# A change to a kernel

A Trainium2 kernel in raw Bass. Each change is traced through the code before it is run; then its result is given, and at the end why.

## The inputs

From the reference program:

~~~python
D_MODEL = 2048
BATCH = 1
SEQ = 256
DEPTH = 2
N_MIXERS = 2
N_POOL_LAYERS = (DEPTH + 1) // 2
N_DSA_LAYERS = DEPTH // 2
POOL_WINDOWS = (2, 4, 8, 16)
N_POOL_GROUPS = 4
POOL_GROUP = D_MODEL // N_POOL_GROUPS
HEAD_DIM = 128
N_HEADS = D_MODEL // HEAD_DIM
N_KV_HEADS = 4
KV_GROUP = N_HEADS // N_KV_HEADS
IDX_HEADS = 16
IDX_DIM = 128
INDEX_TOPK = 256
Q_BLOCK = 128
ROPE_THETA = 500000.0
ROT_DIM = HEAD_DIM // 4
Q_COLS = N_HEADS * HEAD_DIM
K_COLS = N_KV_HEADS * HEAD_DIM
V_COLS = N_KV_HEADS * HEAD_DIM
IQ_COLS = IDX_HEADS * IDX_DIM
IK_COLS = IDX_DIM
IW_COLS = IDX_HEADS
DSA_IN = Q_COLS + K_COLS + V_COLS + IQ_COLS + IK_COLS + IW_COLS
N_MEM = 256
XATTN_HEADS = 4
XATTN_DIM = 128
XATTN_WIDTH = XATTN_HEADS * XATTN_DIM
D_FF = ((8 * D_MODEL + 3 * 256 - 1) // (3 * 256)) * 256
NORM_EPS = 1e-6
kernel_name = "hybrid_pool_dsa_memxattn_block"
_drawn_inputs = setup_inputs
def setup_inputs(seed: int = 0) -> dict:
    key = jax.random.key(seed)
    ks = jax.random.split(key, 16)
    f32 = jnp.float32
    D = D_MODEL
    x = jax.random.normal(ks[0], (BATCH, SEQ, D), f32)
    mem = jax.random.normal(ks[1], (BATCH, N_MEM, D), f32)
    offset = jax.random.randint(ks[2], (BATCH, 1), 0, 4096, dtype=jnp.int32)
    positions = (offset + jnp.arange(SEQ, dtype=jnp.int32)[None, :]).astype(jnp.int32)
    norm_gains = 1.0 + 0.02 * jax.random.normal(ks[3], (DEPTH, 6, D), f32)
    mem_norm = 1.0 + 0.02 * jax.random.normal(ks[4], (D,), f32)
    pool_w = jax.random.normal(ks[5], (N_POOL_LAYERS, N_POOL_GROUPS, POOL_GROUP, POOL_GROUP), f32) * POOL_GROUP ** -0.5
    pool_scale = 1.0 + 0.02 * jax.random.normal(ks[6], (N_POOL_LAYERS, D), f32)
    dsa_w_in = jax.random.normal(ks[7], (N_DSA_LAYERS, D, DSA_IN), f32) * D ** -0.5
    dsa_w_out = jax.random.normal(ks[8], (N_DSA_LAYERS, Q_COLS, D), f32) * Q_COLS ** -0.5
    xattn_wq = jax.random.normal(ks[9], (DEPTH, D, XATTN_WIDTH), f32) * D ** -0.5
    xattn_wkv = jax.random.normal(ks[10], (DEPTH, D, 2 * XATTN_WIDTH), f32) * D ** -0.5
    xattn_wo = jax.random.normal(ks[11], (DEPTH, XATTN_WIDTH, D), f32) * XATTN_WIDTH ** -0.5
    ffn_w_gate_up = jax.random.normal(ks[12], (DEPTH, D, 2 * D_FF), f32) * D ** -0.5
    ffn_w_down = jax.random.normal(ks[13], (DEPTH, D_FF, D), f32) * D_FF ** -0.5
    return {"x": x, "mem": mem, "positions": positions, "norm_gains": norm_gains,
            "mem_norm": mem_norm, "pool_w": pool_w, "pool_scale": pool_scale,
            "dsa_w_in": dsa_w_in, "dsa_w_out": dsa_w_out, "xattn_wq": xattn_wq,
            "xattn_wkv": xattn_wkv, "xattn_wo": xattn_wo,
            "ffn_w_gate_up": ffn_w_gate_up, "ffn_w_down": ffn_w_down}
def setup_inputs(seed=0):
    import zlib
    import numpy as np
    out = dict(_drawn_inputs(seed))
    spreads = {}
    factors = {}
    for name, (base, spread) in spreads.items():
        noise = np.random.default_rng([zlib.crc32(name.encode()), seed]).standard_normal(out[name].shape)
        drawn = base * np.exp(spread * noise) if base else spread * noise
        out[name] = __import__('jax').numpy.asarray(drawn.astype(out[name].dtype))
    for name, factor in factors.items():
        out[name] = (out[name] * factor).astype(out[name].dtype)
    return out
~~~

## The kernel

This version passes the check below. Parts that the changes do not touch are left out, as marked.

~~~python
import numpy as np
import concourse.bass as bass
from concourse import mybir
from contextlib import ExitStack
F32 = mybir.dt.float32
F32R = mybir.dt.float32r
I32 = mybir.dt.int32
ALU = mybir.AluOpType
ACT = mybir.ActivationFunctionType
AX_X = mybir.AxisListType.X
P = 128
T = 256
HALVES = T // P
D = 2048
C = D // P
D_FF = 5632
CF = D_FF // P
LAYERS = 2
POOL_WINDOWS = (2, 4, 8, 16)
REACH = P + max(POOL_WINDOWS)
HEADS, KV_HEADS, IDX_HEADS, X_HEADS = 16, 4, 16, 4
# ... lines 22 to 24 left out
SCALE = float(P) ** -0.5
# ... lines 26 to 31 left out
AHEAD = 4
LAG = 1
MEM_PARTS = C // 2
BANKS = 4
FULL = C // 2
PAIR = 2
DOWN = CF // 2
GLU_GROUPS = D_FF // (2 * P)
OUT_GROUPS = C // BANKS
IDX_UNITS = C // 4
UNITS = (4 * FULL + OUT_GROUPS * PAIR + LAYERS * (FULL + OUT_GROUPS * PAIR + GLU_GROUPS * FULL + OUT_GROUPS * DOWN)
         + IDX_UNITS + 10 * FULL + OUT_GROUPS * FULL)
N_GAINS = 6 * LAYERS + 2
MEM_GAIN, POOL_SCALE = 6 * LAYERS, 6 * LAYERS + 1
# ... lines 46 to 54 left out
class Plan:
    def __init__(self):
        self.place, self.start, self.end, self.units, self.norm = {}, {}, {}, 0, {}
        self.in_set, self.last, self.pending, self.sum_before = [0, 0], 1, {}, {}
# ... lines 59 to 61 left out
        self.group(("mem_keys", 0), FULL)
        self.sum_squares("mem")
        self.turn(("means", 0))
        self.group(("mem_values", 0), FULL)
        self.turn(("means", 1))
        for g in range(OUT_GROUPS):
            self.group(("pool", g), PAIR)
        self.group(("mem_values", 1), FULL)
        self.sum_squares("mixed0")
        self.group(("cross_q", 0), FULL)
        self.sum_squares("before_cross0")
        self.group(("mem_keys", 1), FULL)
        self.cross(0)
        self.ffn(0)
        self.group("idx", IDX_UNITS)
        self.sum_squares("before_mix1")
        for name in SPARSE:
            self.group(name, FULL)
            for _, turn in BESIDE.get(name, ()):
                self.turn(turn, beside=True)
        for g in range(1, OUT_GROUPS):
            self.group(("att_out", g), FULL)
        self.sum_squares("mixed1")
        self.group(("cross_q", 1), FULL)
# ... lines 86 to 88 left out
        assert self.units == UNITS
    def _put(self, name, beside=False):
        which = 1 - self.last
        self.place[name] = which, self.in_set[which]
# ... lines 93 to 96 left out
        if self.last in self.pending:
            self.sum_before[name] = self.pending.pop(self.last)
    def group(self, name, units):
# ... lines 100 to 102 left out
        self.end[name] = self.units
# ... lines 104 to 107 left out
    def sum_squares(self, name):
        self.norm[name] = 1 - self.last, len(self.norm)
        self.set_before[name] = self.in_set[1 - self.last]
        self.pending[1 - self.last] = name
    def cross(self, l):
        self._put(("cross", l), beside=l == 0)
        for g in range(OUT_GROUPS):
            self.group(("cross_out", l, g), PAIR)
        self.sum_squares(f"crossed{l}")
    def ffn(self, l):
        self.group(("glu", l, 0), FULL)
        self.sum_squares(f"before_ffn{l}")
        for g in range(1, GLU_GROUPS):
            self.group(("glu", l, g), FULL)
        for g in range(OUT_GROUPS):
            self.group(("down", l, g), DOWN)
        self.sum_squares(f"ffn{l}")
SPARSE = tuple(("iq", g) for g in range(4)) + ("keys", "values") + tuple(("q", g) for g in range(4)) + (("att_out", 0),)
BESIDE = {
    ("iq", 0): ((4, ("weights", 0)),),
    ("iq", 1): ((5, ("logits", 0)),), ("iq", 2): ((5, ("logits", 1)),), ("iq", 3): ((5, ("logits", 2)),),
    "keys": ((5, ("logits", 3)),), ("q", 1): ((5, ("scores", 0)),),
# ... lines 130 to 133 left out
SUMS = ("mem", "before_cross0", "before_ffn0", "before_mix1", "before_cross1", "before_ffn1")
ROW_SUMS = ("mem", "before_ffn0", "before_mix1", "before_ffn1", "mixed0", "crossed0", "ffn0", "mixed1", "crossed1", "ffn1")
TOKEN_SUMS = ("mem", "before_cross0", "before_mix1", "before_cross1")
Y_ADDED = OUT_GROUPS - 1
Y_SQUARED = OUT_GROUPS - 1 + BANKS
# ... lines 139 to 141 left out
MIXED = ("mixed0", "crossed0", "ffn0", "mixed1", "crossed1", "ffn1")
# ... lines 143 to 148 left out
def hybrid_trunk(nc, xT, x_tokens, memT, positions, averages, vectors, constants, weights, outT, kv_store):
    plan = Plan()
    place_of, start, end, norm = plan.place, plan.start, plan.end, plan.norm
    ctx = ExitStack()
    with ctx:
        at = [(nc.sbuf_base + 31) // 32 * 32]
        def place(name, shape, dt, offset=None):
            size = int(np.prod(shape[1:])) * 4
            if offset is None:
                offset = at[0]
                at[0] += (size + 31) // 32 * 32
            return nc.alloc_sbuf_tensor_at(name, shape, dt, offset=offset)
        def sem(name):
            return ctx.enter_context(nc.semaphore(name))
        K = 1024
        h = place("h", [P, C, T], F32)
        x_at = at[0]
        X = place("X", [P, C, 2 * T], F32R)
# ... lines 167 to 177 left out
        vec = place("vec", [P, N_GAINS, C], F32)
# ... lines 179 to 181 left out
        rstd_pre = place("rstd_pre", [P, T + HALVES], F32)
        rstd_mem = place("rstd_mem", [P, T + HALVES], F32)
        hsum = place("hsum", [P, T], F32)
        cos = place("cos", [ROT, T], F32)
# ... lines 186 to 192 stand in the diff
        total = place("total", [P, 8], F32)
        rtotal = place("rtotal", [P, 8], F32)
        top8 = place("top8", [P, HALVES, 8], F32)
# ... lines 196 to 199 left out
        y_mix = place("y_mix", [P, C, T], F32, base + 64 * K)
        y_ffn = place("y_ffn", [P, C, T], F32, x_at + 16 * K)
        kv = place("kv", [P, 2, BANKS, T], F32, base + 80 * K)
        XM = place("XM", [P, C, 2 * T], F32R, base)
        kv1 = place("kv1", [P, 2, BANKS, T], F32, base + 32 * K)
        average = place("average", [P, len(POOL_WINDOWS), REACH + P], F32, base + 40 * K)
        mem = place("mem", [P, C, T], F32, base + 48 * K)
# ... lines 207 to 216 left out
        keys = place("keys", [P, KV_HEADS, T], F32, base + 8 * K)
# ... lines 218 to 228 left out
        ps = ctx.enter_context(nc.psum_tensor("ps", [P, 2 * BANKS, 2 * T], F32))
# ... lines 230 to 238 left out
        def over(row, n):
            return row.unsqueeze(1).to_broadcast([row.shape[0], n, T])
# ... lines 241 to 253 left out
        std_ready = sem("std_ready")
# ... lines 255 to 265 left out
        npeak_ready = sem("npeak_ready")
# ... lines 267 to 273 left out
        rstd_ready = sem("rstd_ready")
# ... lines 275 to 295 left out
        def filled(eng, name):
            if name in end:
                eng.wait_ge(units_used, end[name])
            else:
                eng.wait_ge(psum_filled, plan.filled[name])
# ... lines 301 to 306 left out
        def _(sp):
# ... lines 308 to 318 left out
            with sp.Fori(1, UNITS // RING - 1) as i:
# ... lines 320 to 322 left out
            for n in range(4):
                sp.wait_ge(h_ready, C * (len(MIXED) - 1) + 4 * n + 4)
# ... lines 325 to 327 left out
        def _(pool):
            def add_square(n, c):
                pool.wait_ge(h_squared, C * n + c + 1)
                if c == 0:
                    nc.gpsimd.tensor_copy(hsum[:, :], sq[:, 0, :]).then_inc(h_added, 1)
                else:
                    pool.wait_ge(h_added, C * n + c)
                    nc.gpsimd.tensor_tensor(hsum[:, :], hsum[:, :], sq[:, c % BANKS, :], ALU.add).then_inc(h_added, 1)
            for c in range(C):
                add_square(0, c)
            for m, name in enumerate(MIXED):
                pool.wait_ge(rstd_ready, norm[name][1] + 1)
                y = y_ffn if name.startswith("ffn") else y_mix
                for c in range(DVE_SCALES, C + DVE_SCALES + POOL_LEAD):
                    if c < C:
                        nc.gpsimd.tensor_tensor(y[:, c, :], y[:, c, :], rstd_post[:, :], ALU.mult).then_inc(y_scaled, 1)
                    done = c - DVE_SCALES - POOL_LEAD
                    if m + 1 < len(SUMS) and done >= 0:
                        if done == 0:
                            pool.wait_ge(ss_ready, norm[SUMS[m]][1] + 1)
                        add_square(m + 1, done)
        @block.scalar
        def _(act):
            seen = Seen(act)
            split = [0]
# ... lines 353 to 360 left out
            def split_until(n):
                while split[0] < min(n, UNITS):
                    split_hi(split[0] // RING * RING, split[0] % RING)
                    split[0] += 1
# ... lines 365 to 371 left out
            def low_out(name, n=BANKS):
                filled(act, name)
                low_free()
                last_low[0] = name
                nc.scalar.activation(low[:, 0:n, :], banks(name)[:, 0:n, T:2 * T], ACT.Copy).then_inc(low_ready, 1)
            def root(name):
                which, n = norm[name]
                act.wait_ge(ss_ready, n + 1)
                if n:
                    act.wait_ge(rstd_ready, n)
                cols = slice(0 if name in ROW_SUMS else T, T + HALVES if name in TOKEN_SUMS else T)
# ... lines 383 to 389 stand in the diff
                    if g > 2:
                        act.wait_ge(y_added, m * Y_ADDED + g - 2)
                    nc.scalar.activation((sq if g > 1 else squares)[:, :, :], y[:, BANKS * (g - 1):BANKS * g, :], ACT.Square).then_inc(y_squared, 1)
                if g < OUT_GROUPS - 1:
                    if gain is None:
                        low_out(group)
                    else:
                        filled(act, group)
                        low_free()
                        last_low[0] = group
                        for b in range(BANKS):
                            ins = nc.scalar.activation(low[:, b, :], banks(group)[:, b, T:2 * T], ACT.Copy, scale=scale(b))
# ... lines 402 to 404 left out
                    elif not name.startswith("crossed"):
# ... lines 406 to 408 left out
                last_low[0] = group
                for b in range(BANKS):
                    if b < BANKS - 1:
                        seen.next(bank_filled)
                    else:
                        filled(act, group)
                    nc.scalar.activation(low[:, b, :], banks(group)[:, b, T:2 * T], ACT.Copy, scale=scale(b)).then_inc(low_ready, 1)
                    if b == 0:
                        square_group()
                    if b == 1:
                        act.wait_ge(y_added, m * Y_ADDED + OUT_GROUPS - 2)
                    for done in ([], [0], [1, 2], [3])[b]:
                        if done < BANKS - 1:
                            act.wait_ge(y_ready, m * (BANKS - 1) + done + 1)
                        else:
                            read_out(act, group)
                        nc.scalar.activation(sq[:, done, :], y[:, BANKS * g + done, :], ACT.Square).then_inc(y_squared, 1)
            def square_h(src, name, c):
# ... lines 427 to 440 stand in the diff
            act.wait_ge(consts_in, 32)
            load_table(ACT.Sqrt)
            for c in range(C):
                if c % 2 == 0:
                    act.wait_ge(mem_in[c // 2], 16)
                nc.scalar.activation(XM[:, c, 0:T], mem[:, c, :], ACT.Copy,
                                     scale=vec[:, MEM_GAIN, c:c + 1]).then_inc(x_hi_ready, 1)
                square_h(mem[:, c, :], "mem", c)
                if c % 2:
                    split_until(c // 2 + 1 if c // 2 < AHEAD else split[0] + 1)
            act.dma_start(h[:, :, :], xT).then_inc(x_in, 16)
            act.wait_ge(x_squared, HALVES)
            nc.scalar.activation(x_rstd[:, 1, :], x_rstd[:, 0, :], ACT.Sqrt, scale=1.0 / D, bias=const("eps")).then_inc(x_std_ready, 1)
            def means_out(n):
                filled(act, ("means", n))
                for c in range(8 * n, 8 * n + 8):
                    nc.scalar.activation(X[:, c, 0:T], means_at(c), ACT.Copy, scale=vec[:, 0, c:c + 1]).then_inc(x_hi_ready, 1)
            split_until(end["mem_keys", 0] + 2)
            low_out(("mem_keys", 0))
            root("mem")
            split_until(end["mem_keys", 0] + AHEAD)
            means_out(0)
            def memory_values(l):
                filled(act, ("mem_values", l))
                act.wait_ge(rstd_ready, 1)
                for th in range(HALVES):
                    ins = nc.scalar.activation((kv, kv1)[l][:, 1, 2 * th:2 * th + 2, :],
                                               banks(("mem_values", l))[:, th, :].rearrange("p (a t) -> p a t", a=2),
                                               ACT.Copy, scale=rstd_mem[:, T + th:T + th + 1])
                ins.then_inc(read_signal(("mem_values", l)), 1)
            split_until(end["mem_values", 0] + AHEAD)
# ... lines 472 to 475 left out
                nc.scalar.activation(table[:, :], red[:, n, :], ACT.Sin).then_inc(rope_ready, 1)
            for g in range(OUT_GROUPS):
# ... lines 478 to 490 stand in the diff
                    nc.scalar.activation(xpT[:, hd, :, :], banks(name)[:, hd, :].rearrange("p (m t) -> p m t", m=2),
                                         ACT.Copy).then_inc(head_T, 1)
# ... lines 493 to 495 left out
                for hd in range(X_HEADS):
                    seen.next(npeak_ready)
# ... lines 498 to 504 stand in the diff
                    split_until(end["mem_keys", 1])
                for hd in range(X_HEADS):
                    head_T_out(hd)
                if l == 0:
                    split_until(end["mem_keys", 1] + 2)
# ... lines 510 to 512 left out
                if l == 0:
                    split_until(end["mem_keys", 1] + AHEAD)
                    low_out(("mem_keys", 1))
                for g in range(OUT_GROUPS):
                    output_group(y_mix, f"crossed{l}", ("cross_out", l, g), g)
                root(f"crossed{l}")
                split_until(end["cross_out", l, OUT_GROUPS - 1] + AHEAD)
                residual(6 * l + 4, f"before_ffn{l}")
            def ffn(l):
                def glu(i, g):
                    which, n = place_of["glu", l, g]
                    before, m = place_of["glu", l, g - 1] if g else place_of["cross_out", l, OUT_GROUPS - 1]
                    act.wait_ge(units_used, i * (2 * FULL) + end["glu", l, g])
# ... lines 526 to 531 left out
                for g in range(2):
                    split_until(end["glu", l, g] + AHEAD)
# ... lines 534 to 537 left out
                with act.Fori(0, GLU_GROUPS // 2 - 1) as i:
                    for k in range(2):
                        for j in range(FULL):
                            split_hi(i * (2 * FULL) + split[0], FULL * k + j)
                        glu(i, 2 + k)
                split[0] += (GLU_GROUPS - 2) * FULL
                last_low[0] = "glu", l, GLU_GROUPS - 1
                for g in range(OUT_GROUPS):
                    if g == OUT_GROUPS - 1:
                        seen.count["bank_filled"] = seen.count.get("bank_filled", 0) + BANKS - 1
                    output_group(y_ffn, f"ffn{l}", ("down", l, g), g)
                root(f"ffn{l}")
                split_until(end["down", l, OUT_GROUPS - 1] + AHEAD)
            cross_attention(0)
            act.wait_ge(mem_keys_out, 2)
            read_out(act, ("mem_values", 1))
# ... lines 554 to 560 stand in the diff
            filled(act, "idx")
            low_free()
            last_low[0] = "idx"
            nc.scalar.activation(low[:, 0, :], banks("idx")[:, 0, T:2 * T], ACT.Copy)
            nc.scalar.activation(low[0:IDX_HEADS, 1, :], banks("idx")[0:IDX_HEADS, 1, T:2 * T], ACT.Copy).then_inc(low_ready, 1)
            def sparse_turn(name):
# ... lines 567 to 569 left out
                if what == "logits":
# ... lines 571 to 573 left out
                    nc.scalar.activation(masked[:, :, :], banks(name)[:, :, 0:KEYS], ACT.Relu, scale=SCALE).then_inc(read_signal(name), 1)
                elif what == "scores":
                    seen.next(npeak_ready)
                    for i in range(HALVES * BANKS):
# ... lines 578 to 586 stand in the diff
                else:
                    filled(act, name)
                    nc.scalar.activation(attended[:, BANKS * g:BANKS * g + BANKS, 0:T], banks(name)[:, :, 0:T], ACT.Copy).then_inc(att_hi_ready, 1)
            for name in SPARSE:
                for unit, turn in BESIDE.get(name, ()):
                    split_until(start[name] + unit + AHEAD)
                    sparse_turn(turn)
                if name == "values":
                    load_table(ACT.Exp)
                    split_until(end["values"] + AHEAD)
                    filled(act, "values")
                    act.wait_ge(rstd_ready, norm["before_mix1"][1] + 1)
                    for th in range(HALVES):
                        ins = nc.scalar.activation(values[:, th, :], banks("values")[:, th, :], ACT.Copy,
                                                   scale=rstd_pre[:, T + th:T + th + 1])
                    ins.then_inc(read_signal("values"), 1)
                elif name != ("att_out", 0):
                    split_until(end[name] + AHEAD)
                    low_out(name)
            for g in range(OUT_GROUPS):
                output_group(y_mix, "mixed1", ("att_out", g), g)
            root("mixed1")
            split_until(end["att_out", OUT_GROUPS - 1] + AHEAD)
            residual(6 + 2, "before_cross1")
# ... lines 611 to 613 left out
        def _(dve):
            seen = Seen(dve)
            split = [0]
            v = nc.vector
            def step(ins):
                ins.then_inc(dve_step, 1)
                seen.next(dve_step)
# ... lines 621 to 624 left out
            def split_until(n):
                while split[0] < min(n, UNITS):
                    split_lo(split[0] // RING * RING, split[0] % RING)
                    split[0] += 1
# ... lines 629 to 632 left out
            def one_over_root(name, out):
                n = norm[name][1]
                cols = slice(0 if name in ROW_SUMS else T, T + HALVES if name in TOKEN_SUMS else T)
                dve.wait_ge(std_ready, n + 1)
                v.reciprocal(out[:, cols], std[:, cols]).then_inc(rstd_ready, 1)
                dve.wait_ge(rstd_ready, n + 1)
            def x_low(src, gain, c, out, wait=1, signal=x_ready):
                if wait:
                    seen.next(x_hi_ready, wait)
# ... lines 642 to 648 stand in the diff
                    c = BANKS * g + b
                    if gain is None:
                        return v.tensor_tensor(y[:, c, :], out[:, b, 0:T], low[:, b, :], ALU.add)
                    return v.scalar_tensor_tensor(y[:, c, :], out[:, b, 0:T], vec[:, gain, c:c + 1], low[:, b, :], ALU.mult, ALU.add)
# ... lines 653 to 657 left out
                if not per_bank:
                    if gain is None:
                        add_low(y[:, BANKS * g:BANKS * g + BANKS, :], group)
                    else:
# ... lines 662 to 664 left out
                        ins.then_inc(read_signal(group), 1)
                        read_out(dve, group)
# ... lines 667 to 669 left out
                for b in range(BANKS):
                    seen.next(low_ready)
                    add_bank(b).then_inc(y_ready if b < BANKS - 1 else read_signal(group), 1)
                    if b == 0:
                        add_squares()
                    if b == BANKS - 2:
                        step(v.tensor_tensor(squares[:, 0:2, :], squares[:, 0:2, :], squares[:, 2:4, :], ALU.add))
                        v.tensor_tensor(squares[:, 0, :], squares[:, 0, :], squares[:, 1, :], ALU.add).then_inc(y_added, 1)
                        seen.next(y_added)
# ... lines 679 to 685 stand in the diff
                    if c < DVE_SCALES:
                        step(v.tensor_tensor(y[:, c, :], y[:, c, :], rstd_post[:, :], ALU.mult))
                    else:
                        seen.next(y_scaled)
                    v.scalar_tensor_tensor(h[:, c, :], y[:, c, :], vec[:, gain, c:c + 1], h[:, c, :],
                                           ALU.mult, ALU.add).then_inc(h_ready, 1)
                    if next_gain is None:
                        continue
                    if c:
                        dve.wait_ge(h_ready, done + c)
                        x_low(h[:, c - 1, :], next_gain, c - 1, X)
# ... lines 697 to 704 stand in the diff
                step(v.tensor_tensor(dst, dst, over(sin[:, :], n), ALU.mult))
                step(v.tensor_tensor(src, src, over(cos[:, :], n), ALU.mult))
                v.tensor_tensor(src, src, dst, ALU.add).then_inc(q_ready, 1)
                seen.next(q_ready)
            dve.wait_ge(consts_in, 32)
            for c in range(C):
# ... lines 711 to 713 left out
                if c % 2:
                    split_until(c // 2 + 1 if c // 2 < AHEAD else split[0] + 1)
                if c in (C - 5, C - 1):
                    th = c // (C - 1)
                    dve.wait_ge(x_tok_in[th], 16)
                    v.tensor_tensor_reduce(x_square[:, th, :], x_tok[:, th, :], x_tok[:, th, :], 1.0, 0.0,
                                           ALU.mult, ALU.add, x_rstd[:, 0, th:th + 1]).then_inc(x_squared, 1)
            dve.wait_ge(x_std_ready, 1)
            step(v.reciprocal(x_rstd[:, 2, :], x_rstd[:, 1, :]))
            for th in range(HALVES):
                v.tensor_scalar(x_tok[:, th, :], x_tok[:, th, :], x_rstd[:, 2, th:th + 1], None, ALU.mult).then_inc(x_normed, 1)
            def rotary_angles():
                dve.wait_ge(pos_in, 16)
                step(v.tensor_copy(pos_f[:, :], pos_i[:, :]))
                step(v.tensor_scalar(ang[:, :], pos_f[:, :], const("inv")[0:ROT, :], None, ALU.mult))
                for n, quarter in enumerate((0.25, 0.0)):
                    r = red[:, n, :]
                    step(v.tensor_scalar(turns_[:, :], ang[:, :], float(1 / (2 * np.pi)), quarter, ALU.mult, ALU.add))
                    step(v.tensor_scalar(turns_[:, :], turns_[:, :], ROUND, None, ALU.add))
                    step(v.tensor_scalar(turns_[:, :], turns_[:, :], -ROUND, None, ALU.add))
                    step(v.scalar_tensor_tensor(r, turns_[:, :], -TWO_PI_A, ang[:, :], ALU.mult, ALU.add))
                    step(v.scalar_tensor_tensor(r, turns_[:, :], -TWO_PI_B, r, ALU.mult, ALU.add))
                    step(v.scalar_tensor_tensor(r, turns_[:, :], -TWO_PI_C, r, ALU.mult, ALU.add))
                    if quarter:
                        step(v.tensor_scalar(r, r, float(np.pi / 2), PI_BELOW, ALU.add, ALU.min))
                    else:
                        step(v.tensor_scalar(r, r, PI_BELOW, None, ALU.min))
                    step(v.tensor_scalar(r, r, -PI_BELOW, None, ALU.max))
                v.tensor_scalar(red[:, 1, :], red[:, 1, :], const("sign")[0:ROT, :], None, ALU.mult).then_inc(ang_ready, 1)
            def memory_keys(l):
                keys_out = (kv, kv1)[l][:, 0, :, :]
                add_low(keys_out, ("mem_keys", l))
                if l == 0:
                    one_over_root("mem", rstd_mem)
                v.tensor_tensor(keys_out, keys_out, over(rstd_mem[:, 0:T], BANKS), ALU.mult).then_inc(mem_keys_out, 1)
# ... lines 749 to 751 left out
            split_until(end["mem_keys", 0] + 2)
            memory_keys(0)
            split_until(end["mem_keys", 0] + AHEAD)
            means_out(0)
            split_until(start["mem_values", 0] + 7)
            rotary_angles()
            split_until(end["mem_values", 0] + AHEAD)
            means_out(1)
            dve.wait_ge(x_in, 16)
# ... lines 761 to 767 stand in the diff
                    ins = v.tensor_scalar(p(i), p(i), rtotal[:, i:i + 1], None, ALU.mult)
# ... lines 769 to 781 stand in the diff
                def head_peak(hd):
# ... lines 783 to 789 stand in the diff
                for hd in range(X_HEADS):
                    head_peak(hd)
                    if hd:
                        head_probs(hd - 1)
                head_probs(X_HEADS - 1)
                if l == 0:
                    split_until(end["mem_keys", 1] + 2)
# ... lines 797 to 799 left out
                                    ALU.subtract).then_inc(att_ready if hd < X_HEADS - 1 else read_signal(name), 1)
                if l == 0:
                    split_until(end["mem_keys", 1] + AHEAD)
# ... lines 803 to 809 stand in the diff
                    which, n = place_of["glu", l, g]
                    out = bank_set(which)
                    dve.wait_ge(low_ready, i * 2 + (low_before + g + 1))
# ... lines 813 to 816 left out
                    v.tensor_tensor(gu[:, :, :], gu[:, :, :], over(rstd_pre[:, 0:T], BANKS), ALU.mult).then_inc(gu_scaled, 1)
                    dve.wait_ge(gu_scaled, i * 2 + (l * GLU_GROUPS + g + 1))
                    dve.wait_ge(silu_ready, i * 2 + (l * GLU_GROUPS + g + 1))
                    v.tensor_tensor(hid[:, :, :], act_gate[:, :, :], gu[:, 2:4, :], ALU.mult).then_inc(hid_ready, 1)
# ... lines 821 to 824 left out
                for g in range(2):
                    split_until(end["glu", l, g] + AHEAD)
                    if g == 0:
                        one_over_root(f"before_ffn{l}", rstd_pre)
                    glu(0, g)
                with dve.Fori(0, GLU_GROUPS // 2 - 1) as i:
                    for k in range(2):
                        for j in range(FULL):
                            split_lo(i * (2 * FULL) + split[0], FULL * k + j)
                        glu(i, 2 + k)
                split[0] += (GLU_GROUPS - 2) * FULL
                seen.count["low_ready"] += GLU_GROUPS
                dve.wait_ge(hidden_ready, (l + 1) * GLU_GROUPS)
                for g in range(OUT_GROUPS):
# ... lines 839 to 845 stand in the diff
            step(v.tensor_tensor(ik[:, :], banks("idx")[:, 0, 0:T], low[:, 0, :], ALU.add))
            v.tensor_tensor(iw_rows[:, :], banks("idx")[0:IDX_HEADS, 1, 0:T], low[0:IDX_HEADS, 1, :],
                            ALU.add).then_inc(read_signal("idx"), 1)
            read_out(dve, "idx")
            step(v.tensor_tensor(ik[:, :], ik[:, :], rstd_pre[:, 0:T], ALU.mult))
            rotate(ik[:, :].unsqueeze(1), 1)
# ... lines 852 to 858 stand in the diff
                    step(v.max(top8[:, th, :], work[:, cols]))
                    step(v.match_replace(work[:, cols], top8[:, th, :], work[:, cols], TAKEN))
            def sparse_turn(name):
                what, g = name
                if what == "weights":
                    filled(dve, name)
                    for th in range(HALVES):
                        ins = v.tensor_scalar(iw[:, th, :], banks(name)[:, th, 0:IDX_HEADS], rstd_pre[:, T + th:T + th + 1], IW_SCALE,
# ... lines 867 to 872 stand in the diff
                        for th, cols in enumerate((slice(0, P), slice(P, KEYS))):
                            hd = BANKS * g + b
                            ins = v.scalar_tensor_tensor(score[:, cols], masked[:, b, cols], iw[:, th, hd:hd + 1], score[:, cols],
                                                         ALU.mult, ALU.add)
# ... lines 877 to 879 left out
                            else:
                                step(ins)
                elif what == "scores":
                    filled(dve, name)
                    for i in range(HALVES * BANKS):
                        b, th = divmod(i, HALVES)
                        cols = slice(0, P) if th == 0 else slice(P, KEYS)
                        ins = v.tensor_tensor_reduce(masked[:, b, cols], banks(name)[:, b, cols], mask[:, cols], 1.0, TAKEN,
# ... lines 888 to 898 stand in the diff
                    v.tensor_tensor(out[:, :, T:2 * T], banks(name)[:, :, 0:T], out[:, :, 0:T].bitcast(F32),
                                    ALU.subtract).then_inc(read_signal(name), 1)
            step(v.memset(score[:, :], 0.0))
            for name in SPARSE:
                for unit, turn in BESIDE.get(name, ()):
                    split_until(start[name] + unit + AHEAD)
                    sparse_turn(turn)
                if name == "values":
                    step(v.tensor_tensor(work[:, :], score[:, :], causal, ALU.add))
                    for _ in range(TOPK // 8):
                        split_until(split[0] + 1)
                        take_8()
                    step(v.tensor_scalar(mask[:, :], work[:, :], TAKEN_BELOW, NEG, ALU.is_gt, ALU.mult))
                    step(v.tensor_tensor(mask[:, :], mask[:, :], causal, ALU.add))
                elif name == "keys":
                    heads_out(keys, name)
                elif name[0] in ("iq", "q"):
                    heads_out(quad[name[1] % 2], name)
            for g in range(OUT_GROUPS):
                output_group(y_mix, "mixed1", ("att_out", g), g)
            residual(y_mix, "mixed1", 6 + 1, 6 + 2)
            cross_attention(1)
            ffn(1)
            residual(y_ffn, "ffn1", 6 + 5)
        @block.tensor
        def _(pe):
# ... lines 925 to 930 left out
            def sum_squares(name):
                which, n = norm[name]
                out = bank_set(which)[:, BANKS - 1, :]
                if plan.set_before[name]:
                    pe.wait_ge(set_read[which], plan.set_before[name])
                if name in MIXED:
                    m = MIXED.index(name)
                    for b in range(BANKS):
# ... lines 939 to 941 left out
                        pe.wait_ge(y_squared, m * Y_SQUARED + OUT_GROUPS + b)
                        ins = mm(out[:, 0:T], ones, sq[:, b, :], start=b == 0, stop=b == BANKS - 1)
                else:
                    pe.wait_ge(h_added, (SUMS.index(name) + 1) * C)
# ... lines 946 to 951 left out
            def group(name, units, x, x_wait=None, i=0, unit_step=0, between={}, bank_by_bank=False):
                set_free(name, i)
                out, u0 = banks(name), start[name]
                def product(j, kk, b):
                    k, slot = 2 * j + kk, (u0 + j) % RING
                    if k == 0 and b == BANKS - 1 and name in plan.sum_before:
                        pe.wait_ge(std_ready, norm[plan.sum_before[name]][1] + 1)
# ... lines 959 to 985 left out
            def named(name, x, x_wait=None, **more):
                group(name, end[name] - start[name], x, x_wait, **more)
# ... lines 988 to 995 left out
            def token_group(name, x, between={}):
                set_free(name)
                for j in range(FULL):
# ... lines 999 to 1002 left out
                    for kk in range(2):
                        k = 2 * j + kk
                        w = slice(kk * BANKS * P, (kk + 1) * BANKS * P)
                        ins = tokens_product(lambda th: banks(name)[:, th, :], x(k), w_hi[:, u % RING, w], w_lo[:, u % RING, w],
                                             k == 0, k == C - 1)
# ... lines 1008 to 1016 left out
            def means(n):
# ... lines 1018 to 1022 left out
                for c in range(8 * n, 8 * n + 8):
                    if c == 8 * n + 6 and name in plan.sum_before:
                        pe.wait_ge(std_ready, norm[plan.sum_before[name]][1] + 1)
# ... lines 1026 to 1041 left out
            for g in range(OUT_GROUPS):
                named(("pool", g), lambda k: X[:, BANKS * g + k, :], lambda k: mean_there(BANKS * g + k),
                      bank_by_bank=g == OUT_GROUPS - 1)
            token_group(("mem_values", 1), in_XM, {2: lambda: sum_squares("mixed0")})
            def cross_attention(l):
                name = "cross", l
                out = banks(name)
                def scores():
                    set_free(name)
                    read_out(pe, ("cross_q", l))
                    if l:
                        pe.wait_ge(kv_loaded, 16)
# ... lines 1054 to 1059 stand in the diff
                def transposed(hd):
                    pe.wait_ge(probs_ready, probs_before[l] + hd + 1)
                    for m in range(2):
# ... lines 1063 to 1072 left out
                named(("cross_q", l), in_X, next_x)
                sum_squares(f"before_cross{l}")
# ... lines 1075 to 1087 left out
                for g in range(OUT_GROUPS):
                    named(("cross_out", l, g), in_X, attention_there if g == 0 else None, bank_by_bank=g == OUT_GROUPS - 1)
                sum_squares(f"crossed{l}")
            def ffn(l):
# ... lines 1092 to 1094 left out
                with pe.Fori(0, GLU_GROUPS // 2 - 1) as i:
                    for k in range(2):
                        group(("glu", l, 2 + k), FULL, in_X, i=i, unit_step=2 * FULL)
# ... lines 1098 to 1100 left out
                with pe.Fori(0, OUT_GROUPS // 2) as i:
                    for k in range(2):
                        group(("down", l, k), DOWN, lambda c: hidden[:, c, :], hidden_there if k == 0 else None,
# ... lines 1104 to 1107 left out
            set_free("idx")
            out = banks("idx")
            for j in range(IDX_UNITS):
                u = start["idx"] + j
                pe.wait_ge(lo_ready, u + 1)
                for kk in range(4):
# ... lines 1114 to 1117 left out
                    mm(out[:, 0, T:2 * T], w_lo[:, u % RING, w], X[:, k, 0:T], start=False, stop=k == C - 1)
                    w = slice(kk * 2 * P + P, kk * 2 * P + P + IDX_HEADS)
                    mm(out[0:IDX_HEADS, 1, :], w_hi[:, u % RING, w], X[:, k, :], start=k == 0, stop=False)
                    ins = mm(out[0:IDX_HEADS, 1, T:2 * T], w_lo[:, u % RING, w], X[:, k, 0:T], start=False, stop=k == C - 1)
                ins.then_inc(units_used, 1)
            sum_squares("before_mix1")
# ... lines 1124 to 1130 left out
            def sparse_turn(name):
# ... lines 1132 to 1140 left out
                elif what == "scores":
                    query_key(name, quad[g % 2], keys[:, g, :])
# ... lines 1143 to 1173 left out
            for g in range(1, OUT_GROUPS):
                named(("att_out", g), in_attended, bank_by_bank=g == OUT_GROUPS - 1)
# ... lines 1176 to 1181 left out
def kernel(**inputs):
# ... lines 1183 to 1187 left out
    q, k, v, iq, ik, iw = (w_in[:, x:y] for x, y in zip(edges, edges[1:]))
    W = BANKS * P
    stream = np.empty((UNITS, P, UNIT), np.float32)
    plan = Plan()
    for name, n in plan.weights:
        at = plan.start[name]
        kind, l, g = (tuple(name) if isinstance(name, tuple) else (name,)) + (None,) * (3 - (len(name) if isinstance(name, tuple) else 1))
        cols = lambda w, g: w[:, g * W:(g + 1) * W]
        if kind == "idx":
            both = np.concatenate([ik, iw, np.zeros((D, 2 * P - P - IDX_HEADS), np.float32)], 1)
# ... lines 1198 to 1205 left out
        elif kind == "cross_q":
            w = a["xattn_wq"][l]
        elif kind == "cross_out":
# ... lines 1209 to 1219 left out
        elif kind == "keys":
# ... lines 1221 to 1226 left out
    def by_feature(x):
        return np.ascontiguousarray(x.T.reshape(C, P, x.shape[0]).transpose(1, 0, 2))
    gains = np.concatenate([a["norm_gains"].reshape(6 * LAYERS, D), a["mem_norm"][None], a["pool_scale"]])
    vectors = np.ascontiguousarray(gains.reshape(N_GAINS, C, P).transpose(2, 0, 1))
# ... lines 1231 to 1254 left out
    out = nc.dram_tensor("outT", (P, C, T), F32, kind="ExternalOutput").ap()
# ... lines 1256 to 1260 left out
~~~

## The check

Each version is built for the chip and then run in the instruction-level simulator with its race detector on. The run must end, and the outputs must be finite and agree with the reference within bounds. A version can fail by a data race, a semaphore race, a deadlock, NaN or inf, wrong values, a read of memory that it has not written, or a refusal by the build. The simulator fills memory that was never written with NaN and refuses most reads of bytes that still belong to an earlier tile.

## Change 1, to the kernel above

~~~diff
--- before.py
+++ after.py
@@ -186,7 +186,7 @@
         sin = place("sin", [ROT, T], F32)
         iw = place("iw", [P, HALVES, IDX_HEADS], F32)
         x_rstd = place("x_rstd", [P, 3, HALVES], F32)
-        cross_scale = place("cross_scale", [P, 2, HALVES], F32)
+        query_scale = place("query_scale", [P, 2, HALVES], F32)
         warm = place("warm", [P, 32], F32)
         peak = place("peak", [P, 8], F32)
         npeak = place("npeak", [P, 8], F32)
@@ -383,7 +383,8 @@
                 nc.scalar.activation(std[:, cols], bank_set(which)[:, BANKS - 1, cols], ACT.Sqrt,
                                      scale=1.0 / D, bias=const("eps")).then_inc(std_ready, 1)
             def output_group(y, name, group, g, gain=None):
-                split_until(end[group] + (AHEAD if g < OUT_GROUPS - 1 else 2))
+                short = end[group] - start[group] == PAIR
+                split_until(end[group] + (AHEAD if g < OUT_GROUPS - 1 - short else 2))
                 scale = lambda b: 1.0 if gain is None else vec[:, gain, BANKS * g + b:BANKS * g + b + 1]
                 m = MIXED.index(name)
                 def square_group():
@@ -427,14 +428,14 @@
                 if c >= BANKS:
                     act.wait_ge(h_added, C * SUMS.index(name) + c - BANKS + 1)
                 nc.scalar.activation(sq[:, c % BANKS, :], src, ACT.Square).then_inc(h_squared, 1)
-            def residual(gain, name, lag=LAG + 1, until=UNITS):
+            def residual(gain, name, split_after=range(LAG + 1, C // 2)):
                 for c in range(C):
                     seen.next(h_ready)
                     nc.scalar.activation(X[:, c, 0:T], h[:, c, :], ACT.Copy,
                                          scale=vec[:, gain, c:c + 1]).then_inc(x_hi_ready, 1)
                     square_h(h[:, c, :], name, c)
-                    if c % 2 and c // 2 >= lag:
-                        split_until(min(split[0] + 1, until))
+                    if c % 2 and c // 2 in split_after:
+                        split_until(split[0] + 1)
             act.dma_start(vec[:, :, :], vectors).then_inc(consts_in, 16)
             act.dma_start(consts[:, :], constants).then_inc(consts_in, 16)
             act.dma_start(pos_i[:, :], positions.to_broadcast([ROT, T])).then_inc(pos_in, 16)
@@ -478,13 +479,14 @@
                 output_group(y_mix, "mixed0", ("pool", g), g, POOL_SCALE)
             split_until(start["mem_values", 1] + 6)
             root("mixed0")
-            residual(2, "before_cross0", 0)
+            residual(2, "before_cross0", range(C // 2))
             memory_values(1)
             def cross_attention(l):
-                split_until(end["cross_q", l] + AHEAD)
+                split_until(end["cross_q", l] + 2)
+                low_out(("cross_q", l))
                 root(f"before_cross{l}")
                 load_table(ACT.Exp)
-                low_out(("cross_q", l))
+                split_until(end["cross_q", l] + AHEAD)
                 name = ("cross", l)
                 def head_T_out(hd):
                     act.wait_ge(head_filled, l * len(CROSS) + CROSS.index(("T", hd)) + 1)
@@ -498,7 +500,7 @@
                     for th in range(HALVES):
                         i = HALVES * hd + th
                         ins = nc.scalar.activation(xp[:, hd, th, :], banks(name)[:, hd, th * T:(th + 1) * T], ACT.Exp,
-                                                   scale=cross_scale[:, 0, th:th + 1], bias=npeak[:, i:i + 1],
+                                                   scale=query_scale[:, 0, th:th + 1], bias=npeak[:, i:i + 1],
                                                    accum_out=total[:, i:i + 1])
                     ins.then_inc(exp_ready, 1)
                 if l == 0:
@@ -554,7 +556,7 @@
             act.dma_start(kv_store, kv1[:, :, :, :]).then_inc(kv_stored, 16)
             act.wait_ge(kv_stored, 16)
             ffn(0)
-            residual(6, "before_mix1", until=end["idx"])
+            residual(6, "before_mix1", (3, 5))
             act.dma_start(kv[:, :, :, :], kv_store).then_inc(kv_loaded, 16)
             split_until(end["idx"] + AHEAD)
             root("before_mix1")
@@ -578,9 +580,12 @@
                         b, th = divmod(i, HALVES)
                         cols = slice(0, P) if th == 0 else slice(P, KEYS)
                         ins = nc.scalar.activation(probs[:, b, cols], masked[:, b, cols], ACT.Exp,
-                                                   scale=SCALE, bias=npeak[:, i:i + 1], accum_out=total[:, i:i + 1])
+                                                   scale=query_scale[:, 0, th:th + 1], bias=npeak[:, i:i + 1],
+                                                   accum_out=total[:, i:i + 1])
                         if i % BANKS == BANKS - 1:
                             ins.then_inc(exp_ready, 1)
+                            if g < 3:
+                                split_until(split[0] + 1)
                 elif what == "T":
                     filled(act, name)
                     nc.scalar.activation(probsT[:, :, :], banks(name)[:, :, 0:KEYS], ACT.Copy).then_inc(read_signal(name), 1)
@@ -642,7 +647,8 @@
                 v.scalar_tensor_tensor(out[:, c, T:2 * T], src, vec[:, gain, c:c + 1],
                                        out[:, c, 0:T].bitcast(F32), ALU.mult, ALU.subtract).then_inc(signal, 1)
             def output_group(y, name, group, g, gain=None):
-                split_until(end[group] + (AHEAD if g < OUT_GROUPS - 1 else 2))
+                short = end[group] - start[group] == PAIR
+                split_until(end[group] + (AHEAD if g < OUT_GROUPS - 1 - short else 0 if short and g == OUT_GROUPS - 1 else 2))
                 per_bank = g == OUT_GROUPS - 1
                 out = banks(group)
                 def add_bank(b):
@@ -679,7 +685,7 @@
                 seen.next(y_ready, BANKS - 1)
                 read_out(dve, group)
                 seen.next(y_squared, BANKS)
-            def residual(y, name, gain, next_gain=None, lag=LAG, until=UNITS):
+            def residual(y, name, gain, next_gain=None, split_after=range(LAG, C // 2)):
                 one_over_root(name, rstd_post)
                 done = MIXED.index(name) * C
                 for c in range(C):
@@ -697,8 +703,8 @@
                     if c == C - 1:
                         dve.wait_ge(h_ready, done + C)
                         x_low(h[:, c, :], next_gain, c, X)
-                    if c % 2 and c // 2 >= lag:
-                        split_until(min(split[0] + 1, until))
+                    if c % 2 and c // 2 in split_after:
+                        split_until(split[0] + 1)
             def rotate(q, n):
                 src, dst = q[0:ROT], swap[:, 0:n, :]
                 step(v.stream_shuffle(dst, src, [(r + ROT // 2) % ROT for r in range(ROT)]))
@@ -761,7 +767,10 @@
             for g in range(OUT_GROUPS):
                 output_group(y_mix, "mixed0", ("pool", g), g, POOL_SCALE)
             split_until(start["mem_values", 1] + 6)
-            residual(y_mix, "mixed0", 1, 2, 1)
+            residual(y_mix, "mixed0", 1, 2, range(1, C // 2))
+            def query_scales():
+                step(v.tensor_scalar(query_scale[:, 0, :], rstd_pre[:, T:T + HALVES], SCALE, None, ALU.mult))
+                step(v.tensor_scalar(query_scale[:, 1, :], rstd_pre[:, T:T + HALVES], -SCALE, None, ALU.mult))
             def normalise(p, i, n, signal):
                 step(v.reciprocal(rtotal[:, i:i + n], total[:, i:i + n]))
                 for i in range(i, i + n):
@@ -769,13 +778,13 @@
                 ins.then_inc(signal, 1)
                 seen.next(signal)
             def cross_attention(l):
-                split_until(end["cross_q", l] + AHEAD)
-                one_over_root(f"before_cross{l}", rstd_pre)
-                step(v.tensor_scalar(cross_scale[:, 0, :], rstd_pre[:, T:T + HALVES], SCALE, None, ALU.mult))
-                step(v.tensor_scalar(cross_scale[:, 1, :], rstd_pre[:, T:T + HALVES], -SCALE, None, ALU.mult))
+                split_until(end["cross_q", l] + 2)
                 seen.next(low_ready)
                 name = "cross_q", l
                 v.tensor_tensor(xq[:, :, :], banks(name)[:, :, 0:T], low[:, :, :], ALU.add).then_inc(read_signal(name), 1)
+                one_over_root(f"before_cross{l}", rstd_pre)
+                query_scales()
+                split_until(end["cross_q", l] + AHEAD)
                 name = "cross", l
                 def order(what, hd):
                     return l * len(CROSS) + CROSS.index((what, hd)) + 1
@@ -783,7 +792,7 @@
                     i = HALVES * hd
                     dve.wait_ge(head_filled, order("s", hd))
                     step(v.reduce_max(peak[:, i:i + HALVES], banks(name)[:, hd, :].rearrange("p (t m) -> p t m", t=HALVES), AX_X))
-                    v.tensor_tensor(npeak[:, i:i + HALVES], peak[:, i:i + HALVES], cross_scale[:, 1, :], ALU.mult).then_inc(npeak_ready, 1)
+                    v.tensor_tensor(npeak[:, i:i + HALVES], peak[:, i:i + HALVES], query_scale[:, 1, :], ALU.mult).then_inc(npeak_ready, 1)
                 def head_probs(hd):
                     seen.next(exp_ready)
                     normalise(lambda i: xp[:, i // HALVES, i % HALVES, :], HALVES * hd, HALVES, probs_ready)
@@ -803,7 +812,8 @@
                     memory_keys(1)
                 for g in range(OUT_GROUPS):
                     output_group(y_mix, f"crossed{l}", ("cross_out", l, g), g)
-                residual(y_mix, f"crossed{l}", 6 * l + 3, 6 * l + 4)
+                split_until(end["cross_out", l, OUT_GROUPS - 1] + 1)
+                residual(y_mix, f"crossed{l}", 6 * l + 3, 6 * l + 4, range(C // 2))
             def ffn(l):
                 low_before = seen.count["low_ready"]
                 def glu(i, g):
@@ -839,7 +849,7 @@
                     output_group(y_ffn, f"ffn{l}", ("down", l, g), g)
             cross_attention(0)
             ffn(0)
-            residual(y_ffn, "ffn0", 5, 6, until=end["idx"])
+            residual(y_ffn, "ffn0", 5, 6, (1, 2, 4, 6))
             split_until(end["idx"] + AHEAD)
             one_over_root("before_mix1", rstd_pre)
             seen.next(low_ready)
@@ -852,7 +862,9 @@
             def heads_out(q, name):
                 split_until(end[name] + AHEAD)
                 add_low(q[:, :, :], name)
-                step(v.tensor_tensor(q[:, :, :], q[:, :, :], over(rstd_pre[:, 0:T], BANKS), ALU.mult))
+                if name == "keys":
+                    step(v.tensor_tensor(q[:, :, :], q[:, :, :], over(rstd_pre[:, 0:T], BANKS), ALU.mult))
+                split_until(split[0] + 1)
                 rotate(q, BANKS)
             def take_8():
                 for th, cols in enumerate((slice(0, P), slice(P, KEYS))):
@@ -867,6 +879,9 @@
                                               ALU.mult, ALU.mult)
                     ins.then_inc(read_signal(name), 1)
                     read_out(dve, name)
+                    for th in range(HALVES):
+                        step(v.tensor_scalar(iw[:, th, :], iw[:, th, :], rstd_pre[:, T + th:T + th + 1], None, ALU.mult))
+                    query_scales()
                 elif what == "logits":
                     read_out(dve, name)
                     for b in range(BANKS):
@@ -888,11 +903,15 @@
                                                      ALU.add, ALU.max, peak[:, i:i + 1])
                     ins.then_inc(read_signal(name), 1)
                     read_out(dve, name)
-                    v.tensor_scalar(npeak[:, :], peak[:, :], -SCALE, None, ALU.mult).then_inc(npeak_ready, 1)
+                    v.tensor_tensor(npeak[:, :].rearrange("p (b t) -> p b t", b=BANKS), peak[:, :].rearrange("p (b t) -> p b t", b=BANKS),
+                                    query_scale[:, 1, :].unsqueeze(1).to_broadcast([P, BANKS, HALVES]),
+                                    ALU.mult).then_inc(npeak_ready, 1)
                     for half in range(2):
                         seen.next(exp_ready)
                         normalise(lambda i: probs[:, i // HALVES, slice(0, P) if i % HALVES == 0 else slice(P, KEYS)],
                                   half * BANKS, BANKS, probs_ready)
+                        if g < 3:
+                            split_until(split[0] + 1)
                 elif what == "o":
                     seen.next(att_hi_ready)
                     out = attended[:, BANKS * g:BANKS * g + BANKS]
@@ -1054,6 +1073,8 @@
                     else:
                         pe.wait_ge(mem_keys_out, 1)
                     for hd in range(X_HEADS):
+                        if hd == BANKS - 1 and name in plan.sum_before:
+                            pe.wait_ge(std_ready, norm[plan.sum_before[name]][1] + 1)
                         for th in range(HALVES):
                             ins = mm(out[:, hd, th * T:th * T + T], xq[:, hd, th * P:th * P + P], kv[:, 0, hd, :], start=True, stop=True)
                         ins.then_inc(head_filled, 1)
~~~

### Trace

1. Hunks in order.
- `cross_scale` becomes `query_scale`, `[P, 2, HALVES]` as before.
- ACT `output_group`: groups of length PAIR split less far ahead at g = 2.
- ACT `residual`: `split_after` replaces `lag` and `until`.
- ACT `cross_attention`: `low_out` moves ahead of `root`; the split is cut in two.
- ACT `residual(6, "before_mix1", (3, 5))`.
- ACT scores: AP scale, plus splits for g < 3.
- DVE `output_group`, `residual`, `query_scales`, `cross_attention`: the xq add precedes `one_over_root`.
- DVE `heads_out`: the rstd multiply stays for "keys" only, with one more split.
- DVE weights turn: second multiply of `iw`, and `query_scales()`.
- DVE scores: `npeak` by `tensor_tensor`, and splits.
- PE cross scores: a new `std_ready` wait at `hd == BANKS - 1`.

2. Name and size. Both old uses of `cross_scale` as ACT scale and npeak factor are renamed, and its two writes move into `query_scales`, defined before `cross_attention` is called. No bytes move.

3. Bank 3 in cross attention. Formerly xq followed `one_over_root`, so a PE that had passed `read_out(pe, ("cross_q", l))` knew the sum of squares had been read. That is now lost. Could scores overwrite the sum? For l = 1, `sum_squares` after cross_q uses set `1 - last`, and `_put(("cross", 1))` takes that same set and pops the pending sum. Scores for hd = 3 fill bank 3, where `bank_set(which)[:, BANKS - 1, ...]` holds the sum; the added `pe.wait_ge(std_ready, ...)` precedes exactly that matmul. For l = 0, `group(("mem_keys", 1))` comes next and takes the sum's set; `product` waits on `std_ready` at k = 0, b = 3. Cross 0, placed opposite mem_keys, lies in cross_q's set, guarded by `read_out`. Closed.

4. Does that wait cycle? ACT's `root` needs `ss_ready` (PE's sum, issued before the scores) and `rstd_ready` of the earlier norm. It does not need the scores. DVE's xq add needs only `low_ready` and the filled banks. `low_out` and the DVE `seen.next(low_ready)` remain one each, in the same order relative to other lows. No cycle.

5. Units. Slot depth RING is on a left-out line; UNITS = 32 + 8 + 560 + 4 + 80 + 32 = 716, and the GLU loops advance 16 units per trip. The tightest plausible value, 4 (= AHEAD), is used below: unit u then needs unit u−4 consumed.

6. Short groups. With e = end of group 3, g = 2 splits to end + 2 = e on both engines. At g = 3 ACT goes to e + 2, DVE to e. PE needs only units below e for group 3 and the sum that follows cross_out. DVE `split_until(e + 1)` takes unit e, whose high part ACT has. For pool, the unchanged `start["mem_values", 1] + 6` needs units 0 and 1 consumed, which precede `sum_squares("mixed0")` at 2.

7. Residual after cross_out. DVE splits units e+1..e+8 at c = 1, 3, ..., 15. At c = 7, unit e+4 needs GLU unit 0, chunks 0 and 1; `x_low` has reached chunk 6. At c = 15, unit e+8 needs GLU unit 4, chunks 8 and 9: done. ACT, at e+4 after `root`, splits e+4 at c = 5 up to e+9 at c = 15. The last needs unit 5, chunks 10 and 11, and low part e+5, which DVE gives at c = 9. DVE's e+8 uses ACT's c = 13 split. No mutual wait. Totals e+9 and e+10 stay below `end["glu", l, 0] + AHEAD` = e+12, so the split count entering the GLU loop is unchanged.

8. Residual into idx, d = end of down. DVE starts at d+2, with splits at c = 3, 5, 9, 13: units d+2..d+5. Unit d+4 needs idx unit 0 (chunks 0..3; `x_low` at 8), d+5 needs idx unit 1 (chunks 4..7; at 12). ACT from d+4 splits d+4 at c = 7 and d+5 at c = 11. DVE can run to chunk 7 while ACT holds at c = 7, so idx unit 0 completes. The idx loop's exact x wait is left out. Both counts end at d+6, under `end["idx"] + AHEAD` = d+8.

9. Scale algebra. Queries lose rstd. Indexer: relu(s·r) = r·relu(s) for r > 0, so the second multiply of `iw` by `rstd_pre[:, T + th]` restores it; `read_out` lies between the two writes, and each is a `step`. Attention: query tokens are on the partitions of each half, `query_scale[:, 0, th]` is SCALE·r, and npeak uses −SCALE·r of the same th. Keys keep their multiply. "before_mix1" is in TOKEN_SUMS, so columns T and T+1 exist. NEG is unseen, but it is scaled by a similar positive factor as before.

10. Orders around `query_scale`. DVE rewrites it in the weights turn, after its `exp_ready` waits of cross attention 0; ACT reads it after `npeak_ready`, issued after those steps completed. In cross attention 1 the rewrite follows the last scores' `exp_ready`. No race.

11. npeak operands: `[P, 4, 2]` views of 8 columns, i = 2b + th, matching `divmod(i, HALVES)`; the broadcast is on a free dimension, as in `over`. All operands are SBUF at partition 0, so the two-input quadrant warning of the Trainium skill (VectorE) does not apply. The AP scale is a `[128,1]` pointer operand, which the Trainium skill (ScalarE) admits with bias and accumulator.

12. `heads_out`: with the multiply removed, does `rotate`'s shuffle read q before `add_low` has landed? The body of `add_low` is left out. The removed multiply read q at that same point without a further wait, and `memory_keys(1)` reads `keys_out` straight after `add_low`. In `output_group` only the branch without `add_low` carries its own `read_out`. So the wait appears to sit inside `add_low`. PE still gets all partitions through `q_ready`.

13. `heads_out` extra split, unit end+4: it needs the next group's unit 0. For iq0, the next set held the weights turn, already read by DVE; for iq1 the logits turn. For keys, ACT goes on to `end["values"] + AHEAD`. The take_8 splits start one unit later, so they end one later; TOPK is left out. PE can run to q1 unit 4 with nothing further from DVE but the low parts, and ACT splits to start of q1 + 9, so one unit more fits unless the old count sat exactly on that edge.

14. Scores splits. Scores 0 at q1 unit 5: DVE and ACT stand at start+9 and add two, needing units 5 and 6 consumed, which PE reaches after the scores matmuls; then `heads_out` reaches start+13, needing q2 unit 0. Its set is the scores' set, already read. For q3, the split needs att_out unit 0, that is, the first heads attended. The BESIDE lines for q2, q3 and att_out are left out. A cycle would need scores 3 placed before att_out unit 0; nothing printed shows that, and the `g < 3` guards avoid extra splits in that turn.

15. Weighing. The riskiest new access is the hd = 3 score matmul over the pending sum; it is closed by the added `std_ready` wait. What remains is a possible deadlock in the extra splits, depending on hidden lines (step 14). No printed line leads to a failure, so the forecast is a pass.

Verdict before the run: it passes the check (chance of passing: 77 in 100).

### Result

The version passed the check.

## Why change 1 passed

A near version failed with a data race:

~~~text
PsumBankConflict: PSUM bank conflict (core 0): PE WRITE(ps) and the earlier Activation READ(ps) both use PSUM bank 7, partitions 0-31, and nothing orders them: the earlier instruction is Activation instruction #860 and engine PE is only synchronized with Activation instructions through #859.
Prior Instruction I-2205 : ACT Activation wait:S[rstd_ready]>=8 out=[dt.float32@std_62_set+256:[[258, 128], [1, 2]]] in=[dt.float32@ps_set+3840:[[4096, 128], [1, 2]], dt.float32@consts_59_set+642:[[643, 128], [1, 1]], 0.00048828125, 0] func=ActivationFunctionType.Sqrt  update:S[std_ready]++1
[cut]
~~~

From that version to this one:

~~~diff
--- before.py
+++ after.py
@@ -1074,4 +1074,6 @@
                         pe.wait_ge(mem_keys_out, 1)
                     for hd in range(X_HEADS):
+                        if hd == BANKS - 1 and name in plan.sum_before:
+                            pe.wait_ge(std_ready, norm[plan.sum_before[name]][1] + 1)
                         for th in range(HALVES):
                             ins = mm(out[:, hd, th * T:th * T + T], xq[:, hd, th * P:th * P + P], kv[:, 0, hd, :], start=True, stop=True)
~~~

It could most easily have broken at bank 3 of the set used by `("cross", 1)`. `sum_squares` leaves its sum in `bank_set(which)[:, BANKS - 1, :]`, and the head-3 scores write that bank.

Formerly DVE ran `one_over_root` before the xq add, so `read_out(pe, ("cross_q", l))` implied that ACT had read the sum. The change puts `low_out` before `root` and the xq add before `one_over_root`, so that implication is gone. In its place stands `pe.wait_ge(std_ready, norm[plan.sum_before[name]][1] + 1)` at `hd == BANKS - 1`.

The near version lacks only this wait. Its message names an ACT Sqrt from `ps_set+3840`: 3840 = 7 · 512 + 256, so bank 7, column 256. Its `rstd_ready>=8` matches n = 8, `before_cross1`. PE was synchronized only through ACT #859, likely `low_out`; the Sqrt is #860. The message's tail, which would name the PE write, is cut; but the only lines that differ put the wait directly before the head-3 matmul, heads 0 to 2 write banks 4 to 6, and with the wait the run passes, so the PE write is the head-3 matmul.

The rule that decides is the message's: the two accesses to one bank must be ordered. The Trainium skill's PSUM page makes an overlapping PE write and ScalarE read of one bank and quadrant a `PSUM_COLLISION`; the near version on a chip is not run. For l = 0 the wait in `product` of `("mem_keys", 1)` does the same work.

The trace in hindsight. The forecast was right. Step 3 decided it: it found the lost ordering and the wait that replaces it, and the near version's message agrees.

Step 9's "each is a `step`" is false for the first write of `iw`: that is a plain `v.tensor_scalar` signalled by `ins.then_inc(read_signal(name), 1)`; only the second multiplies are steps. Step 12's "only the branch without `add_low`" is short by one: the gain branch and the per-bank path both carry `read_out(dve, group)`.

Steps 5, 8, 12, 13 and 14 rested on left-out lines: RING, the idx x wait, the body of `add_low`, TOPK and part of BESIDE. The pass settles, in the simulator, that the added splits do not deadlock and that `rotate` reads no unordered bytes.

To carry over. When a reordering lets a consumer be released before another engine's read that used to precede it, check whether the next write to the same PSUM bank relied on that release, and look for a direct wait on that reader.
